# A change to a kernel

A Trainium2 kernel in raw Bass. Each change is traced through the code before it is run; then its result is given, and at the end why.

## The inputs

From the reference program:

~~~python
D_MODEL = 1024
BATCH = 1
SEQ = 512
DEPTH = 1
DEC_BATCH = 8
DEC_SEQ = 4
PAST_LEN = 256
PAGE_SIZE = 128
N_META = 16
EPS = 1e-6
D_FF = 2816
NH_M = 4
DH_M = D_MODEL // NH_M
D_M = NH_M * DH_M
CONV_W = 4
CHUNK_M = 64
NH_D = 8
DH_D = D_MODEL // (2 * NH_D)
DK_D = 2 * DH_D
DV_D = 2 * DH_D
D_D = NH_D * DV_D
ROT_DIM = DH_D // 4
ROPE_THETA = 500000.0
Q_BLOCK = 128
IN_WIDTHS = (D_M, D_M, NH_M, NH_M, NH_D * DK_D, NH_D * DK_D, D_D, D_MODEL, D_MODEL)
N_IN = sum(IN_WIDTHS)
kernel_name = "mlstm_diffattn_gated_hybrid_step"
~~~

The reference program's inputs, by name, type and shape:

~~~text
x_prompt: float32 [1, 512, 1024]
x_sample: float32 [8, 4, 1024]
cache_k: float32 [1, 20, 128, 8, 128]
cache_v: float32 [1, 20, 128, 8, 128]
page_table: int32 [8, 2]
state_C: float32 [1, 8, 4, 256, 256]
state_n: float32 [1, 8, 4, 256]
state_m: float32 [1, 8, 4]
state_conv: float32 [1, 8, 3, 1024]
meta_tokens: float32 [16, 1024]
ffn1_norm: float32 [1, 1024]
ffn1_w_gate: float32 [1, 1024, 2816]
ffn1_w_up: float32 [1, 1024, 2816]
ffn1_w_down: float32 [1, 2816, 1024]
mix_norm: float32 [1, 1024]
w_in: float32 [1, 1024, 7176]
conv_w: float32 [1, 4, 1024]
conv_b: float32 [1, 1024]
w_mq: float32 [1, 4, 256, 256]
w_mk: float32 [1, 4, 256, 256]
w_mv: float32 [1, 4, 256, 256]
b_igate: float32 [1, 4]
b_fgate: float32 [1, 4]
mlstm_norm: float32 [1, 4, 256]
lambda_q1: float32 [1, 64]
lambda_k1: float32 [1, 64]
lambda_q2: float32 [1, 64]
lambda_k2: float32 [1, 64]
subln: float32 [1, 128]
w_proj_a: float32 [1, 1024, 1024]
w_proj_b: float32 [1, 1024, 1024]
w_out: float32 [1, 1024, 1024]
ffn2_norm: float32 [1, 1024]
ffn2_w_gate: float32 [1, 1024, 2816]
ffn2_w_up: float32 [1, 1024, 2816]
ffn2_w_down: float32 [1, 2816, 1024]
final_norm: float32 [1024]
~~~

## The kernel

This version passes the check below. Parts that the changes do not touch are left out, as marked.

~~~python
from contextlib import ExitStack
import numpy as np
import concourse.bass as bass
from concourse import mybir
D = 1024
SEQ, NMETA, NB, DSEQ = 512, 16, 8, 4
PAST, PAGE = 256, 128
DFF = 2816
HM, DHM = 4, 256
HD, DHD = 8, 64
ROT, THETA = 16, 500000.0
EPS = 1e-6
LAMBDA_INIT = 0.2
NP_ = SEQ + NMETA
NS = NB * DSEQ
T = NP_ + NS
H2 = T // 2
DT = D // 128
FT = DFF // 128
KD = FT // 2
# ... lines 21 to 28 left out
EXT = 3 + NP_ + NB * 7
# ... lines 30 to 33 left out
C_BM = C_BLK + NS
C_SEL = C_BM + NB
# ... lines 36 to 39 left out
C_EPS = C_M1 + 1
C_N = C_EPS + 1
# ... lines 42 to 53 left out
    half = ROT // 2
# ... lines 55 to 81 left out
def build(nc, ins, outs, const_ap):
# ... lines 83 to 89 left out
    with ctx:
        cursor = [16512]
        def at(name, shape, dt, offset=None):
            size = int(np.prod(shape[1:])) * 4
            if offset is None:
                offset = cursor[0]
                cursor[0] += (size + 31) // 32 * 32
            return nc.alloc_sbuf_tensor_at(name, shape, dt, offset=offset)
# ... lines 98 to 100 left out
        slots = cursor[0]
# ... lines 102 to 104 left out
        slots_end = cursor[0]
        con = at("con", [128, C_N], f32)
        ones = at("ones", [128, 128], f32)
        gcol = at("gcol", [128, G_N], f32)
        tA = at("tA", [128, T], f32)
        tB = at("tB", [128, T], f32)
        rstd = at("rstd", [128, T], f32)
        small = at("small", [128, 64], f32)
        R = cursor[0]
# ... lines 114 to 123 left out
        TB4 = DT * T * 4
        RQ = R + EXT * DT * 4 + TB4
        E = at("E", [128, DT, EXT], f32, R)
        cc = at("cc", [128, DT, T], f32, R + EXT * DT * 4)
        qm = at("qm", [128, DT, T], f32, RQ)
# ... lines 129 to 131 left out
        RW = RV + 6 * D * 4
        rows = at("rows", [HM, 5, T], f32, RW)
# ... lines 134 to 139 left out
        gw = at("gw", [128, DT, 36], f32, RQ)
        gw_hi = at("gw_hi", [128, DT, 36], f32r, RQ + 1152)
        gw_lo = at("gw_lo", [128, DT, 36], f32r, RQ + 2304)
        sconv = at("sconv", [24, D], f32, RQ + 4096)
        cvt = at("cvt", [128, DT, 27], f32, slots + 24576)
        cvo = at("cvo", [27, D], f32, slots + 24576 + 1024)
        xs = at("xs", [128, DT, NS], f32, slots + 24576 + 1024 + 4096)
        Cb = at("Cb", [128, 4, 2, DHM], f32, slots)
        CT = at("CT", [128, 2, 2, DHM], f32, slots + 8192)
        kwb = at("kwb", [128, NB, DHM], f32, slots + 12288)
        nst = at("nst", [NB, HM, DHM], f32, slots + 20480)
        nrow = at("nrow", [NS, DHM], f32, slots + 24576)
        cpo = at("cpo", [128, 2, DHM], f32, slots + 25600)
        npo = at("npo", [1, D], f32, slots + 27648)
        assert slots + 27648 + 4096 <= slots_end
# ... lines 155 to 160 stand in the diff
               for i in range(3)]
        qz = at("qz", [128, 2, 2, T], f32, R + 2 * TB4 + 4 * NP_ * 4)
        assert (4 * NP_ + 4 * T) * 4 <= TB4
        Qbd = at("Qbd", [128, NB, HD, 64], f32, R + 2 * TB4)
# ... lines 165 to 169 left out
        KT = [[at(f"KT{b}{i}", [128, 4, PAST + NS], f32, o) for i, o in enumerate(where)] for b, where in
              enumerate(((slots + 24576, slots + 24576 + KT4), (R - 256 - 3 * T * 4, RW + 3328)))]
        assert slots + 24576 + 2 * KT4 <= slots_end and KT4 <= 3 * T * 4 and 3328 + KT4 <= 5 * T * 4
        o_hi = at("o_hi", [128, DT, T], f32r, R + TB4)
        o_lo = at("o_lo", [128, DT, T], f32r, R + 2 * TB4)
        m_hi = at("m_hi", [128, DT, T], f32r, R)
        m_lo = at("m_lo", [128, DT, T], f32r, RV)
        assert RW + 5 * T * 4 + 2048 + 64 <= REND, (RW + 5 * T * 4 + 2112, REND)
        assert R + 2 * FT * T * 4 <= REND
        ps = ctx.enter_context(nc.psum_tensor("ps", [128, 8, 512], f32))
# ... lines 180 to 185 left out
        gsub = small[:, 25:26]
# ... lines 187 to 201 left out
        def sem(name):
            return ctx.enter_context(nc.semaphore(name))
# ... lines 204 to 208 left out
        ring_full, ring_act, ring_dve = sem("ring_full"), sem("ring_act"), sem("ring_dve")
        evac = [sem(f"evac{s}") for s in range(2)]
        tile_hi, tile_lo, om_prod = sem("tile_hi"), sem("tile_lo"), sem("om_prod")
# ... lines 212 to 229 left out
        p_qkv = two_tiles("qkv", 3 * DT // 2, win, OFF_QKV)
# ... lines 231 to 244 left out
        def load(sp, p, j, s):
# ... lines 246 to 249 left out
            sp.dma_start(raw[s][:, 0:p.nk, :], panel(p.w[s], p.row[s], p.nk, col)).then_inc(loaded[s], 16)
# ... lines 251 to 254 left out
        def split_lo(v, p, j, s):
            v.wait_ge(hi_done[s], j + p.before)
            v.tensor_tensor(w_lo[s][:, 0:p.nk, :], raw[s][:, 0:p.nk, :],
                            w_hi[s][:, 0:p.nk, :].bitcast(f32), ALU.subtract).then_inc(lo_done[s], 1)
        def product(pe, p, j, s, bank, x_hi, x_lo, k0=0, first=True, last=True):
# ... lines 260 to 268 left out
        def two(bank):
            return ps[:, bank:bank + 2, 0:H2]
        def tok(t):
            return t.rearrange("p (b n) -> p b n", b=2)
        def dyn(t, j):
            return t[:, bass.ds(j, 1), :].rearrange("p o (b n) -> p (o b) n", b=2)
# ... lines 275 to 296 left out
        jobs, first_job = [], {}
# ... lines 298 to 308 left out
        def ring_done(eng, n):
            eng.wait_ge(ring_act if jobs[n] == "a" else ring_dve, jobs[:n + 1].count(jobs[n]))
# ... lines 311 to 313 left out
        def ring_wait(eng, n):
            eng.wait_ge(ring_full, n + 1)
            return ring_bank(n)
        def wide(bank, rows_, cols):
            return ps[0:rows_, bank:bank + 2, :].rearrange("p b n -> p (b n)")[:, 0:cols]
# ... lines 319 to 324 left out
        stored = sem("stored")
        st_state = [sem(f"st_state{i}") for i in range(4)]
        st_k = [sem(f"st_k{i}") for i in range(2)]
        st_c = sem("st_c")
        ones_ready, lam_row, lam_exp, lam_neg = sem("ones_ready"), sem("lam_row"), sem("lam_exp"), sem("lam_neg")
        sq_ready, sq_used, rstd_ready = sem("sq_ready"), sem("sq_used"), sem("rstd_ready")
        xt_ready, xhi_ready, xlo_done = sem("xt_ready"), sem("xhi_ready"), sem("xlo_done")
        gw_zero, ghi, glo, gates_full, gates_read = (sem("gw_zero"), sem("ghi"), sem("glo"), sem("gates_full"),
                                                     sem("gates_read"))
        xs_ready, cvt_ready, conv_ready, c_ready = sem("xs_ready"), sem("cvt_ready"), sem("conv_ready"), sem("c_ready")
        row_arg, row_fun, m_ready = sem("row_arg"), sem("row_fun"), sem("m_ready")
        qs_ready, kwb_ready = sem("qs_ready"), sem("kwb_ready")
# ... lines 337 to 343 stand in the diff
        rot_ready, qz_ready, s_full, max_ready, e_ready = (sem("rot_ready"), sem("qz_ready"), sem("s_full"),
                                                           sem("max_ready"), sem("e_ready"))
        a_ready, at_full, at_ready, o_full, o_ready = (sem("a_ready"), sem("at_full"), sem("at_ready"),
                                                       sem("o_full"), sem("o_ready"))
        qbd_ready, smax_ready, sp_ready = sem("qbd_ready"), sem("smax_ready"), sem("sp_ready")
        osq_ready, ofac_ready, on_ready, ohi_ready = sem("osq_ready"), sem("ofac_ready"), sem("on_ready"), sem("ohi_ready")
        t2 = [tA, tB]
# ... lines 351 to 353 left out
        def _(sp):
            xp = ins["x_prompt"][0]
            sp.dma_start(con[:, :], const_ap[:, 0:C_N]).then_inc(in_c, 16)
# ... lines 357 to 370 left out
            sp.dma_start(vecs[G_SUB:G_SUB + 1, :], ins["subln"]).then_inc(in_small, 16)
# ... lines 372 to 401 left out
            sp.dma_start(conv_prompt[0, 0], cvo[0:3, :]).then_inc(stored, 16)
            sp.dma_start(conv_sample[0].rearrange("b j d -> (b j) d"), cvo[3:27, :]).then_inc(stored, 16)
            sp.wait_ge(m_ready, 1)
            with nc.allow_non_contiguous_dma(reason="a few words"):
                sp.dma_start(m_prompt[0].rearrange("a h -> h a"), mout[:, 0:1]).then_inc(stored, 16)
                sp.dma_start(m_sample[0].rearrange("b h -> h b"), mout[:, 1:9]).then_inc(stored, 16)
            begin(sp, "states")
            sp.wait_ge(stored, 64)
# ... lines 410 to 424 left out
            sp.dma_start(n_sample[0], nst[:, :, :]).then_inc(stored, 16)
            for h in range(HM):
                sp.wait_ge(c_fin, h + 1)
                sp.dma_start(C_prompt[0, 0, h].rearrange("(v p) k -> p v k", p=128), cpo[:, :, :]).then_inc(st_c, 16)
            sp.wait_ge(n_fin, 1)
            sp.dma_start(n_prompt[0].rearrange("a h d -> a (h d)"), npo[:, :]).then_inc(stored, 16)
            for i in range(4):
                sp.wait_ge(st_state[i], 16 * len(pairs) // 4)
            sp.wait_ge(st_c, 16 * HM)
            sp.wait_ge(stored, 16 * 6)
# ... lines 435 to 440 left out
            for part in range(2):
                for i, (t0, n) in enumerate(BLOCKS):
                    ring_done(sp, first_job["rotary"] + 16 + 6 * part + i)
                    if part == 0:
                        dst = v_prompt[0, 0, t0:t0 + n] if i < 5 else v_sample[0].rearrange("b t h d -> (b t) h d")
                        sp.dma_start(dst.rearrange("t h d -> t (h d)"), vtok[0:n, i, :]).then_inc(stored, 16)
# ... lines 447 to 482 left out
            for t in range(5):
                ring_done(sp, first_job["last"] + t)
                if t == 0:
                    sp.dma_start(y_prompt[0, 0:96, :], xtok[16:112, 0, :]).then_inc(stored, 16)
                elif t < 4:
                    sp.dma_start(y_prompt[0, 112 * t - 16:112 * t + 96, :], xtok[:, t, :]).then_inc(stored, 16)
                else:
                    sp.dma_start(y_prompt[0, 432:512, :], xtok[0:80, 4, :]).then_inc(stored, 16)
# ... lines 491 to 493 left out
        def _(pe):
# ... lines 495 to 630 left out
            def state_q(n):
                h, b = pairs[n]
                pe.wait_ge(ct_ready, n + 1)
                for vt in range(2):
                    for kt in range(2):
                        c0 = NS * (2 * h + vt) + DSEQ * b
# ... lines 637 to 639 left out
            for n, (h, b) in enumerate(pairs):
# ... lines 641 to 643 left out
                for vt in range(2):
                    for kt in range(2):
                        c0 = kt * DHM + vt * 128
# ... lines 647 to 660 left out
            for half in range(2):
                mm = pe.matmul(ps[0:NB, 4 + half, :], con[0:NS, C_BM:C_BM + NB],
                               ktok[0:NS, 5, 512 * half:512 * half + 512], start=True, stop=True)
            mm.then_inc(nn_full, 1)
            for h in range(HM):
                if h >= 1:
                    pe.wait_ge(c_fin, h)
                for vt in range(2):
                    for blk in range(5):
                        nt = 128
                        mm = pe.matmul(ps[:, 7, DHM * vt:DHM * vt + DHM],
                                       vtok[0:nt, blk, DHM * h + 128 * vt:DHM * h + 128 * vt + 128],
                                       ktok[0:nt, blk, DHM * h:DHM * h + DHM], start=blk == 0, stop=blk == 4)
# ... lines 674 to 676 left out
                for blk in range(5):
                    nt = BLOCKS[blk][1]
                    mm = pe.matmul(ps[0:1, 4 + half, :], ones[0:nt, 0:1],
                                   ktok[0:nt, blk, 512 * half:512 * half + 512], start=blk == 0, stop=blk == 4)
# ... lines 681 to 697 stand in the diff
                        mm = pe.matmul(out, km[:, 2 * h + k, t0:t0 + nt], qm[:, 2 * h + k, q0:q0 + nq],
                                       start=k == 0, stop=k == 1)
                    return mm
                score(ps[:, 0, 0:SPLIT], 0, 0, SPLIT)
# ... lines 702 to 704 left out
                    nq = NP_ - t0 if blk < 5 else NS
                    pe.wait_ge(p_ready, 6 * h + max(blk - 1, 1))
                    score(ps[0:nt, (blk + 1) % 2, 0:nq], blk, t0, nq).then_inc(sc_full, 1)
                if h >= 1:
# ... lines 709 to 714 stand in the diff
                        if blk == 5:
                            out = ps[:, b + 1, NP_ - SPLIT:T - SPLIT]
                            pe.matmul(out, w, P6[0:nt, WOFF[5]:WOFF[5] + NS], start=False, stop=True,
                                      skip_group_check=True)
# ... lines 719 to 727 left out
                            pe.matmul(ps[:, b, t0:SPLIT], w, P6[0:nt, WOFF[blk]:WOFF[blk] + SPLIT - t0],
                                      start=blk == 0, stop=True, skip_group_check=True)
                        q0 = max(t0, SPLIT)
                        pe.matmul(ps[:, b + 1, q0 - SPLIT:NP_ - SPLIT], w,
# ... lines 732 to 737 stand in the diff
                        mm = pe.matmul(ps[:, half, 0:H2], ones[:, :], tC[:, o, half * H2:(half + 1) * H2],
                                       start=o == 0, stop=o == 1, skip_group_check=True)
                mm.then_inc(ssh_full, 1)
# ... lines 741 to 751 left out
            n = first_job["rotary"]
            for i in range(2 * DT):
                ring_free(pe, n)
                for half in range(2):
                    mm = pe.matmul(ps[:, ring_bank(n) + half, 0:H2], con[:, C_ROT:C_ROT + 128],
                                   qkv[:, i, half * H2:(half + 1) * H2], start=True, stop=True)
# ... lines 758 to 768 left out
            def scores(g):
# ... lines 770 to 779 left out
                for m in range(2):
# ... lines 781 to 788 left out
                    c0 = q0 if i < 4 else 248
# ... lines 790 to 911 left out
        def _(act):
            def copy(out, in_, scale=1.0):
                return act.activation(out, in_, ACT.Copy, scale=scale)
# ... lines 915 to 917 left out
            def norm(r, final=False):
                for i in range(DT):
                    if i >= 2:
                        act.wait_ge(sq_used, DT * r + i - 1)
                    act.activation(t2[i % 2][:, :], X[:, i, :], ACT.Square).then_inc(sq_ready, 1)
                act.wait_ge(sq_used, DT * (r + 1))
                act.activation(tok(rstd[:, :]), two(4), ACT.Ln, bias=con[:, C_EPS:C_EPS + 1],
                               scale=1.0 / D).then_inc(rstd_ready, 1)
                act.wait_ge(rstd_ready, 2 * r + 1)
                act.activation(rstd[:, :], rstd[:, :], ACT.Exp, scale=-0.5).then_inc(rstd_ready, 1)
                if not final:
                    for i in range(DT):
                        act.wait_ge(xt_ready, DT * r + i + 1)
                        copy(xn_hi[:, i, :], t2[i % 2][:, :]).then_inc(xhi_ready, 1)
            def gated(p, func, to_hi):
                act.activation(small[0:1, 60:61], con[0:1, 0:1], func)
                def body(j, q, jn):
# ... lines 935 to 937 left out
                    act.activation(tok(tA[:, :]), two(0), func).then_inc(evac[0], 1)
                    prepare(q, jn, 1)
                    if to_hi is not None:
                        act.wait_ge(evac[1], j + (p.ev0 + 1))
                        copy(dyn(to_hi, j), tok(tB[:, :])).then_inc(tile_hi, 1)
# ... lines 943 to 970 left out
            for i in range(DT):
                if jobs[i] == "a":
                    b = ring_wait(act, i)
                    copy(X[:, i, 0:448], ps[:, b, 0:448])
                    copy(X[:, i, 448:560], ps[:, b + 1, 0:112]).then_inc(ring_act, 1)
            act.wait_ge(lam_row, 1)
            act.activation(lam2[:, 0:2], lam2[:, 0:2], ACT.Exp).then_inc(lam_exp, 1)
# ... lines 978 to 992 left out
            copy(gw_hi[:, :, :], gw[:, :, :]).then_inc(ghi, 1)
            end(act, act_stage)
            begin(act, "xm")
            def xm_out(j):
# ... lines 997 to 999 left out
                copy(e[:, 3 + NP_:EXT].rearrange("p (b s) -> p b s", s=7)[:, :, 3:7],
                     ps[:, 1, NP_ - H2:H2].rearrange("p (b t) -> p b t", t=DSEQ)).then_inc(evac[0], 1)
# ... lines 1002 to 1006 left out
            act.activation(rows[:, 2, :], rows[:, 2, :], ACT.Exp).then_inc(row_fun, 1)
            act.wait_ge(row_fun, 1)
            act.activation(rows[:, 2, :], rows[:, 2, :], ACT.Ln, bias=1.0).then_inc(row_fun, 1)
            act.wait_ge(row_arg, 2)
            act.activation(rows[:, 0, :], rows[:, 0, :], ACT.Exp).then_inc(row_fun, 1)
            act.activation(wrow, wrow, ACT.Exp).then_inc(row_fun, 1)
            for m in range(1, 8):
                if jobs[n + m] == "a":
                    b = ring_wait(act, n + m)
                    nt = BLOCKS[m - 1][1] if m < 7 else 27
                    copy(vtok[0:nt, m - 1, :] if m < 7 else cvo[:, :], wide(b, nt, D)).then_inc(ring_act, 1)
            for h in range(HM + 1):
# ... lines 1019 to 1022 left out
                if h >= 1:
                    for i in (2 * h - 2, 2 * h - 1):
                        b = ring_wait(act, n + 9 + 2 * i)
                        copy(tok(qm[:, i, :]), two(b)).then_inc(ring_act, 1)
                        b = ring_wait(act, n + 10 + 2 * i)
                        copy(tok(km[:, i, :]), two(b), DHM ** -0.5).then_inc(ring_act, 1)
            end(act, act_stage)
            begin(act, "states")
            b = ring_wait(act, first_job["states"])
            copy(nT, ps[:, b, 0:64].rearrange("p (k s) -> p k s", k=2)).then_inc(ring_act, 1)
            for n in range(len(pairs)):
# ... lines 1034 to 1036 left out
                copy(CT[:, n % 2, :, :].rearrange("p a b -> p (a b)"), ps[:, n % 2, :]).then_inc(ct_ready, 1)
            act.wait_ge(iq_full, len(pairs))
            copy(inter.rearrange("p i s -> p (i s)"), ps[:, 6, 0:256])
            for h in range(HM):
                act.wait_ge(cf_full, h + 1)
                if h >= 1:
                    act.wait_ge(st_c, 16 * h)
# ... lines 1044 to 1068 stand in the diff
            begin(act, "om")
            def om_body(j, q, jn):
                for s in range(2):
                    prepare(q, jn, s)
                    act.wait_ge(mm_done[s], j + (p_om.before + 1))
                    act.wait_ge(tile_lo, j * 2 + (s + p_om.lo0))
                    act.activation(tok(t2[s][:, :]), two(2 * s), ACT.Sigmoid).then_inc(evac[s], 1)
                    act.wait_ge(om_prod, j * 2 + (s + 1))
                    copy(dyn(hm_hi, j * 2 + s), tok(t2[s][:, :])).then_inc(ohi_ready, 1)
# ... lines 1078 to 1082 left out
            plain(p_qkv, lambda j: copy(dyn(qkv, j * 2), two(0)).then_inc(evac[0], 1))
            end(act, act_stage)
            begin(act, "rotary")
            for m in range(12):
                n = first_job["rotary"] + 16 + m
                if jobs[n] == "a":
                    blk = m % 6
                    nt = BLOCKS[blk][1]
                    b = ring_wait(act, n)
                    if m >= 8:
                        act.wait_ge(st_k[blk % 2], 16 * (blk // 2))
                    copy(vtok[0:nt, blk, :] if m < 6 else kout[0:nt, blk % 2, :], wide(b, nt, D)).then_inc(ring_act, 1)
            end(act, act_stage)
            begin(act, "attend")
            for g in range(5 * HD + 3):
                if g < 5 * HD:
# ... lines 1099 to 1104 left out
                    for m in range(2):
# ... lines 1106 to 1109 left out
                        e = act.activation(dst, src, ACT.Exp, bias=rowmax[0:nq, c + m:c + m + 1],
                                           accum_out=rowsum[0:nq, c + m:c + m + 1])
                    e.then_inc(e_ready, 1)
                if 2 <= g < 5 * HD + 2:
                    at_copy(*divmod(g - 2, 5))
                if g >= 3 and (g - 3) % 5 == 4:
                    h = (g - 3) // 5
                    act.wait_ge(o_full, h + 1)
                    copy(qkv[:, h, 0:SPLIT], ps[:, 6, 0:SPLIT])
                    copy(qkv[:, h, SPLIT:NP_], ps[:, 7, 0:NP_ - SPLIT]).then_inc(o_ready, 1)
            end(act, act_stage)
            begin(act, "sample")
            for b in range(NB):
                n = score_job(b)
                for g in range(2):
                    bank = ring_wait(act, n + 2 * g)
                    copy(KT[b % 2][0][:, :, 128 * g:128 * g + 128],
                         ps[:, bank, :].rearrange("p (h n) -> p h n", h=4)).then_inc(ring_act, 1)
                act.wait_ge(smax_ready, b + 1)
                if b >= 2:
                    act.wait_ge(ring_full, value_job(b - 2) + 1)
                c = 3 * (b % 2)
                act.activation(Psm[:, b % 2, :], ps[0:64, ring_bank(n + 4), 0:PAST + NS], ACT.Exp,
# ... lines 1133 to 1154 stand in the diff
            begin(act, "b")
            gated(p_b, ACT.Sigmoid, m_hi)
            end(act, act_stage)
            begin(act, "out")
# ... lines 1159 to 1171 left out
            for t in range(5):
                n = first_job["last"] + t
                if jobs[n] == "a":
                    copy(xtok[:, t, :], wide(ring_wait(act, n), 112, D)).then_inc(ring_act, 1)
        @block.vector
        def _(v):
# ... lines 1178 to 1185 left out
            def norm(r, gain, hi0, final=False):
                v.wait_ge(rstd_ready, 2 * r + 2)
                def lo(i):
                    v.wait_ge(xhi_ready, hi0 + i + 1)
                    v.tensor_tensor(xn_lo[:, i, :], t2[i % 2][:, :], xn_hi[:, i, :].bitcast(f32),
                                    ALU.subtract).then_inc(xlo_done, 1)
                for i in range(DT):
# ... lines 1193 to 1195 left out
                    v.scalar_tensor_tensor(out, X[:, i, :], gcol[:, gain + i:gain + i + 1], rstd[:, :],
                                           ALU.mult, ALU.mult).then_inc(xt_ready, 1)
# ... lines 1198 to 1201 left out
            def up(p, lo_of):
                def body(j, q, jn):
# ... lines 1204 to 1207 left out
                    v.tensor_tensor(tok(tB[:, :]), two(2), tok(tA[:, :]), ALU.mult).then_inc(evac[1], 1)
                    prepare(q, jn, 1)
                    v.wait_ge(tile_hi, j + (p.hi0 + 1))
                    v.tensor_tensor(dyn(h_lo, j), tok(tB[:, :]), dyn(h_hi, j).bitcast(f32),
                                    ALU.subtract).then_inc(tile_lo, 1)
                loop(v, p, body)
            def down(p):
                def add(j, e):
                    v.wait_ge(mm_done[1], j * 2 + (e + p.before + 1))
                    v.scalar_tensor_tensor(dyn(X, j * 2 + e), two(2 * e), 0.5, dyn(X, j * 2 + e),
                                           ALU.mult, ALU.add).then_inc(evac[e], 1)
# ... lines 1219 to 1231 left out
            for i in range(DT):
                if jobs[i] == "d":
                    b = ring_wait(v, i)
# ... lines 1235 to 1242 left out
            v.scalar_tensor_tensor(lam2[:, 2:3], lam2[:, 1:2], LAMBDA_INIT, lam2[:, 0:1],
                                   ALU.subtract, ALU.subtract).then_inc(lam_neg, 1)
            b = ring_wait(v, DT)
# ... lines 1246 to 1248 left out
            v.scalar_tensor_tensor(mv, con[0:64, C_M1:C_M1 + 1], neglam[0:64, :], con[0:64, C_M0:C_M0 + 1],
                                   ALU.mult, ALU.add).then_inc(ring_dve, 1)
# ... lines 1251 to 1266 left out
            v.tensor_tensor(gw_lo[:, :, :], gw[:, :, :], gw_hi[:, :, :].bitcast(f32), ALU.subtract).then_inc(glo, 1)
# ... lines 1268 to 1270 left out
            def xm_body(j, q, jn):
# ... lines 1272 to 1277 left out
                v.tensor_copy(e[:, 3 + NP_:EXT].rearrange("p (b s) -> p b s", s=7)[:, :, 3:7],
                              ps[:, 3, NP_ - H2:H2].rearrange("p (b t) -> p b t", t=DSEQ)).then_inc(evac[1], 1)
# ... lines 1280 to 1285 left out
            v.tensor_scalar(tok(r[4]), ps[0:4, 4:6, 0:H2], bgate[:, 0:1], None, ALU.add).then_inc(gates_read, 1)
            v.tensor_copy(tok(r[0]), ps[32:36, 4:6, 0:H2]).then_inc(gates_read, 1)
            es = E[:, :, 3 + NP_:EXT].rearrange("p i (b s) -> p i b s", s=7)
            b = ring_wait(v, n)
# ... lines 1290 to 1299 left out
            v.scalar_tensor_tensor(r[2], r[1], 2.0, r[0], ALU.mult, ALU.subtract).then_inc(row_arg, 1)
# ... lines 1301 to 1318 left out
            v.tensor_tensor(sam(r[0]), sam(r[1]), sam(r[4])[:, :, DSEQ - 1:DSEQ].to_broadcast([HM, NB, DSEQ]),
                            ALU.subtract).then_inc(row_arg, 1)
            v.wait_ge(m_ready, 1)
            v.tensor_scalar(r[3], r[3], -1.0, None, ALU.mult)
            for i in range(DT):
# ... lines 1324 to 1335 left out
                if i == 3:
                    bank = ring_wait(v, n + 8)
# ... lines 1338 to 1342 left out
                    v.tensor_copy(small2[:, 80:208], ps[:, bank + 1, 0:128]).then_inc(ring_dve, 1)
            v.wait_ge(ring_full, n + 25)
            link(v.memset(ktok[:, 4, :], 0.0))
            for blk, (t0, nt) in enumerate(BLOCKS):
                bank = ring_wait(v, n + 25 + blk)
                v.tensor_tensor(ktok[0:nt, blk, :].rearrange("p (h d) -> p h d", h=HM),
                                wide(bank, nt, D).rearrange("p (h d) -> p h d", h=HM),
                                acol[0:nt, blk, 1, :].unsqueeze(2).to_broadcast([nt, HM, DHM]),
                                ALU.mult).then_inc(ring_dve, 1)
# ... lines 1352 to 1359 left out
            for h in range(HM):
                c = v.tensor_tensor(nqs[:, 2 * h:2 * h + 2, :].rearrange("p k (b t) -> p k b t", t=DSEQ),
                                    qs[:, 2 * h:2 * h + 2, :].rearrange("p k (b t) -> p k b t", t=DSEQ),
                                    nT.rearrange("p k (b h) -> p k b h", h=HM)[:, :, :, h:h + 1].to_broadcast([128, 2, NB, DSEQ]),
                                    ALU.mult)
            c.then_inc(qs_ready, 1)
            link(v.tensor_tensor(nst[:, :, :], nst[:, :, :], dec8.unsqueeze(2).to_broadcast([NB, HM, DHM]), ALU.mult))
            for n, (h, b) in enumerate(pairs):
                if b == 0:
                    if h >= 1:
                        v.wait_ge(cu_full, NB * h)
                    v.tensor_tensor(kwb[0:NS, :, :],
                                    ktok[0:NS, 5, DHM * h:DHM * h + DHM].unsqueeze(1).to_broadcast([NS, NB, DHM]),
                                    con[0:NS, C_BM:C_BM + NB].unsqueeze(2).to_broadcast([NS, NB, DHM]),
                                    ALU.mult).then_inc(kwb_ready, 1)
                v.wait_ge(cu_full, n + 1)
                st = Cb[:, n % 4, :, :].rearrange("p a b -> p (a b)")
                v.scalar_tensor_tensor(st, st, wbc[:, h, DSEQ * b + DSEQ - 1:DSEQ * b + DSEQ], ps[:, 2 + n % 2, :],
                                       ALU.mult, ALU.add).then_inc(c_new, 1)
            v.wait_ge(nn_full, 1)
            v.tensor_tensor(nst[:, :, :].rearrange("p h d -> p (h d)"), nst[:, :, :].rearrange("p h d -> p (h d)"),
                            wide(4, NB, D), ALU.add).then_inc(n_new, 1)
            v.wait_ge(nf_full, 1)
# ... lines 1383 to 1397 stand in the diff
                    d = P6[0:nt, WOFF[blk]:WOFF[blk] + nt]
                    c = v.tensor_tensor(d, d, mask, ALU.mult)
                link(c)
                for blk, (t0, nt) in enumerate(BLOCKS):
                    nq_ = NP_ - t0 if blk < 5 else NS
                    v.wait_ge(sc_full, 6 * h + blk + 1)
                    if blk == 0:
                        v.tensor_tensor(P6[:, 0:SPLIT], ps[:, 0, 0:SPLIT], P6[:, 0:SPLIT], ALU.mult)
                        v.tensor_tensor(P6[:, SPLIT:NP_], ps[:, 1, 0:NP_ - SPLIT], P6[:, SPLIT:NP_],
                                        ALU.mult).then_inc(p_ready, 1)
                    else:
# ... lines 1409 to 1415 stand in the diff
                link(c)
                for half, (c0, c1) in enumerate(((0, SPLIT), (SPLIT, T))):
# ... lines 1418 to 1432 stand in the diff
            end(v, dve_stage)
            begin(v, "om")
            def om_body(j, q, jn):
# ... lines 1436 to 1442 stand in the diff
            loop(v, p_om, om_body)
            end(v, dve_stage)
            begin(v, "a_qkv")
            def a_body(j, q, jn):
# ... lines 1447 to 1449 left out
                v.tensor_tensor(dyn(M, j), two(2), tok(tA[:, :]), ALU.mult).then_inc(evac[1], 1)
# ... lines 1451 to 1453 left out
            def qkv_body(j, q, jn):
# ... lines 1455 to 1457 left out
                v.tensor_copy(dyn(qkv, j * 2 + 1), two(2)).then_inc(evac[1], 1)
# ... lines 1459 to 1463 left out
            for i in range(2 * DT):
                bank = ring_wait(v, first_job["rotary"] + i)
                v.tensor_tensor(tok(t2[i % 2][:, :]), two(bank), tok(sin), ALU.mult).then_inc(ring_dve, 1)
                link(v.tensor_tensor(qkv[:, i, :], qkv[:, i, :], cos, ALU.mult))
                v.tensor_tensor(qkv[:, i, :], qkv[:, i, :], t2[i % 2][:, :], ALU.add).then_inc(rot_ready, 1)
            for m in range(12):
                n = first_job["rotary"] + 16 + m
                if jobs[n] == "d":
                    blk = m % 6
                    nt = BLOCKS[blk][1]
                    bank = ring_wait(v, n)
                    if m >= 8:
                        v.wait_ge(st_k[blk % 2], 16 * (blk // 2))
                    v.tensor_copy(vtok[0:nt, blk, :] if m < 6 else kout[0:nt, blk % 2, :], wide(bank, nt, D)).then_inc(ring_dve, 1)
# ... lines 1478 to 1482 left out
            def scaled_q(h):
# ... lines 1484 to 1486 left out
                v.tensor_scalar(qz[64:128, h % 2, 1, 0:NP_], qkv[64:128, h, 0:NP_], DHD ** -0.5, None,
                                ALU.mult).then_inc(qz_ready, 1)
            def combine(g):
# ... lines 1490 to 1497 left out
                v.scalar_tensor_tensor(Pat[g % 3][0:nq_, 0, 0:nk], Pat[g % 3][0:nq_, 1, 0:nk], rinv[0:nq_, c + 1:c + 2],
                                       Pat[g % 3][0:nq_, 0, 0:nk], ALU.mult, ALU.add).then_inc(a_ready, 1)
# ... lines 1500 to 1529 left out
            for b in range(NB + 1):
                if b >= 1:
                    c = 3 * ((b - 1) % 2)
                    ring_done(v, score_job(b - 1) + 4)
                    link(v.reciprocal(srm[:, c + 2:c + 3], srm[:, c + 1:c + 2]))
                    v.tensor_scalar(Psm[:, (b - 1) % 2, :], Psm[:, (b - 1) % 2, :], srm[:, c + 2:c + 3], mv, ALU.mult,
                                    ALU.mult).then_inc(sp_ready, 1)
                if b < NB:
                    n = score_job(b)
                    for g in range(2):
                        bank = ring_wait(v, n + 2 * g + 1)
                        v.tensor_copy(KT[b % 2][1][:, :, 128 * g:128 * g + 128],
                                      ps[:, bank, :].rearrange("p (h n) -> p h n", h=4)).then_inc(ring_dve, 1)
                    bank = ring_wait(v, n + 4)
                    c = 3 * (b % 2)
                    v.reduce_max(srm[:, c:c + 1], ps[0:64, bank, 0:PAST + NS], AX.X, negate=True).then_inc(smax_ready, 1)
                if b >= 1:
                    n = value_job(b - 1)
                    bank = ring_wait(v, n)
                    v.tensor_copy(AT3[:, (b - 1) % 2, 0:2, :], ps[:, bank, 0:64].rearrange("p (g s) -> p g s", g=2))
                    v.tensor_copy(AT3[0:NS, (b - 1) % 2, 2, :], ps[0:NS, bank, 64:96]).then_inc(ring_dve, 1)
                    bank = ring_wait(v, n + 1)
                    v.tensor_copy(qkv[:, 0:DT, NP_ + 4 * b - 4:NP_ + 4 * b],
# ... lines 1553 to 1563 stand in the diff
            begin(v, "b")
            def b_body(j, q, jn):
                prepare(q, jn, 0)
                v.wait_ge(evac[0], j + (p_b.ev0 + 1))
                v.wait_ge(mm_done[1], j + (p_b.before + 1))
                v.wait_ge(tile_lo, j * 2 + p_b.lo0)
                v.tensor_tensor(tok(tB[:, :]), two(2), tok(tA[:, :]), ALU.mult).then_inc(tile_lo, 1)
                v.wait_ge(tile_lo, j * 2 + (p_b.lo0 + 1))
                v.tensor_tensor(tok(tB[:, :]), tok(tB[:, :]), dyn(M, j), ALU.add).then_inc(evac[1], 1)
                prepare(q, jn, 1)
                v.wait_ge(tile_hi, j + (p_b.hi0 + 1))
                v.tensor_tensor(dyn(m_lo, j), tok(tB[:, :]), dyn(m_hi, j).bitcast(f32),
                                ALU.subtract).then_inc(tile_lo, 1)
# ... lines 1577 to 1579 left out
            def wo_body(j, q, jn):
                for s in range(2):
                    prepare(q, jn, s)
                    v.wait_ge(mm_done[s], j + (p_wo.before + 1))
                    v.tensor_tensor(dyn(X, j * 2 + s), two(2 * s), dyn(X, j * 2 + s), ALU.add).then_inc(evac[s], 1)
# ... lines 1585 to 1597 left out
            for t in range(5):
                n = first_job["last"] + t
                if jobs[n] == "d":
                    v.tensor_copy(xtok[:, t, :], wide(ring_wait(v, n), 112, D)).then_inc(ring_dve, 1)
# ... lines 1602 to 1623 left out
~~~

## The check

Each version is built for the chip and then run in the instruction-level simulator with its race detector on. The run must end, and the outputs must be finite and agree with the reference within bounds. A version can fail by a data race, a semaphore race, a deadlock, NaN or inf, wrong values, a read of memory that it has not written, or a refusal by the build. The simulator fills memory that was never written with NaN and refuses most reads of bytes that still belong to an earlier tile.

## Change 1, to the kernel above

~~~diff
--- before.py
+++ after.py
@@ -155,6 +155,11 @@
         hm_hi = at("hm_hi", [128, DT, T], f32r, R)
         hm_lo = at("hm_lo", [128, DT, T], f32r, R + TB4)
         M = at("M", [128, DT, T], f32, RQ + TB4)
+        u4 = at("u4", [128, HM, T], f32, slots + 24576)
+        fac4 = at("fac4", [128, HM, T], f32, RQ + TB4)
+        assert slots + 24576 + HM * T * 4 <= slots_end
+        ofac = at("ofac", [128, HD, T], f32, slots + 2 * KD * 512)
+        assert slots + 2 * KD * 512 + HD * T * 4 <= slots_end
         qkv = at("qkv", [128, 3 * DT, T], f32, R)
         assert R + 3 * TB4 <= RQ + TB4
         Pat = [at(f"Pat{i}", [128, 2, NP_], f32, R + 2 * TB4 + 2 * NP_ * 4 * i if i < 2 else slots + 24576)
@@ -337,7 +342,8 @@
         ct_full, ct_ready, cu_full, c_new, iq_full = sem("ct_full"), sem("ct_ready"), sem("cu_full"), sem("c_new"), sem("iq_full")
         nn_full, n_new, nf_full, n_fin, cf_full, c_fin = (sem("nn_full"), sem("n_new"), sem("nf_full"), sem("n_fin"),
                                                           sem("cf_full"), sem("c_fin"))
-        bc_full, bc_ready, wt_ready, we_ready = sem("bc_full"), sem("bc_ready"), sem("wt_ready"), sem("we_ready")
+        bM_full, bM_ready, bm_full, bm_ready = sem("bM_full"), sem("bM_ready"), sem("bm_full"), sem("bm_ready")
+        wt_ready, we_ready, om_gated = sem("wt_ready"), sem("we_ready"), sem("om_gated")
         sc_full, p_ready, num_full, sqh_ready = sem("sc_full"), sem("p_ready"), sem("num_full"), sem("sqh_ready")
         ssh_full, u_ready, ln_ready, fac_ready, hm_ready = (sem("ssh_full"), sem("u_ready"), sem("ln_ready"),
                                                             sem("fac_ready"), sem("hm_ready"))
@@ -681,17 +687,19 @@
             mm.then_inc(nf_full, 1)
             end(pe, pe_stage)
             begin(pe, "heads")
+            def spread(h, row):
+                for half in range(2):
+                    mm = pe.matmul(ps[:, half, 0:H2], con[0:HM, C_SEL + 128 * h:C_SEL + 128 * h + 128],
+                                   rows[:, row, half * H2:(half + 1) * H2], start=True, stop=True)
+                return mm
             for h in range(HM):
-                if h >= 1:
+                if h == 0:
+                    spread(0, 2).then_inc(bM_full, 1)
+                    pe.wait_ge(bM_ready, 1)
+                else:
                     pe.wait_ge(u_ready, h)
-                for w in range(2):
-                    if w == 1:
-                        pe.wait_ge(bc_ready, 2 * h + 1)
-                    for half in range(2):
-                        mm = pe.matmul(ps[:, half, 0:H2], con[0:HM, C_SEL + 128 * h:C_SEL + 128 * h + 128],
-                                       rows[:, 2 + w, half * H2:(half + 1) * H2], start=True, stop=True)
-                    mm.then_inc(bc_full, 1)
-                pe.wait_ge(bc_ready, 2 * h + 2)
+                spread(h, 3).then_inc(bm_full, 1)
+                pe.wait_ge(bm_ready, h + 1)
                 def score(out, blk, q0, nq):
                     t0, nt = BLOCKS[blk]
                     for k in range(2):
@@ -709,6 +717,8 @@
                     pe.wait_ge(hm_ready, h)
                 for blk, (t0, nt) in enumerate(BLOCKS):
                     pe.wait_ge(p_ready, 6 * h + blk + 1)
+                    if blk == 5 and h + 1 < HM:
+                        spread(h + 1, 2).then_inc(bM_full, 1)
                     for o in range(3):
                         w = vtok[0:nt, blk, DHM * h + 128 * o:DHM * h + 128 * o + 128] if o < 2 else ones[0:nt, :]
                         b = 2 + 2 * o
@@ -732,6 +742,8 @@
                                   P6[0:nt, WOFF[blk] + q0 - t0:WOFF[blk] + NP_ - t0],
                                   start=blk == 0, stop=True, skip_group_check=True)
                 mm.then_inc(num_full, 1)
+                if h + 1 < HM:
+                    pe.wait_ge(bM_ready, h + 2)
                 for o in range(2):
                     pe.wait_ge(sqh_ready, 2 * h + o + 1)
                     for half in range(2):
@@ -1044,25 +1056,26 @@
                 copy(cpo[:, :, :].rearrange("p a b -> p (a b)"), ps[:, 7, :]).then_inc(c_fin, 1)
             end(act, act_stage)
             begin(act, "heads")
+            act.wait_ge(bM_full, 1)
+            copy(tok(tA[:, :]), two(0)).then_inc(bM_ready, 1)
             for h in range(HM):
-                act.wait_ge(bc_full, 2 * h + 1)
-                if h >= 1:
-                    act.wait_ge(hm_ready, h)
-                copy(tok(tA[:, :]), two(0)).then_inc(bc_ready, 1)
-                act.wait_ge(bc_full, 2 * h + 2)
-                act.activation(tok(rstd[:, :]), two(0), ACT.Exp).then_inc(bc_ready, 1)
+                act.wait_ge(bm_full, h + 1)
+                act.activation(tok(rstd[:, :]), two(0), ACT.Exp).then_inc(bm_ready, 1)
                 act.wait_ge(wt_ready, h + 1)
                 act.activation(P6[:, 0:WOFF[4]], P6[:, 0:WOFF[4]], ACT.Exp)
                 act.activation(P6[0:16, WOFF[4]:WOFF[5]], P6[0:16, WOFF[4]:WOFF[5]], ACT.Exp)
                 act.activation(P6[0:NS, WOFF[5]:], P6[0:NS, WOFF[5]:], ACT.Exp).then_inc(we_ready, 1)
+                if h + 1 < HM:
+                    act.wait_ge(bM_full, h + 2)
+                    copy(tok(tA[:, :]), two(0)).then_inc(bM_ready, 1)
                 act.wait_ge(num_full, h + 1)
                 for o in range(2):
                     act.activation(tC[:, o, 0:SPLIT], ps[:, 2 + 2 * o, 0:SPLIT], ACT.Square)
                     act.activation(tC[:, o, SPLIT:T], ps[:, 3 + 2 * o, 0:T - SPLIT], ACT.Square).then_inc(sqh_ready, 1)
-                act.wait_ge(u_ready, h + 1)
-                act.activation(rstd[:, :], rstd[:, :], ACT.Ln).then_inc(ln_ready, 1)
-                act.wait_ge(ln_ready, h + 1)
-                act.activation(rstd[:, :], rstd[:, :], ACT.Exp, scale=-0.5).then_inc(fac_ready, 1)
+            act.wait_ge(u_ready, HM)
+            act.activation(u4[:, :, :], u4[:, :, :], ACT.Ln).then_inc(ln_ready, 1)
+            act.wait_ge(ln_ready, 1)
+            act.activation(fac4[:, :, :], u4[:, :, :], ACT.Exp, scale=-0.5).then_inc(fac_ready, 1)
             for s in range(2):
                 split_hi(act, p_om, 0, s)
             end(act, act_stage)
@@ -1133,22 +1146,23 @@
                                bias=srm[:, c:c + 1], accum_out=srm[:, c + 1:c + 2]).then_inc(ring_act, 1)
             end(act, act_stage)
             begin(act, "subln")
-            for h in range(HD + 1):
-                if h < HD:
+            for half in range(2):
+                for h in range(4 * half, 4 * half + 4):
                     if h >= 2:
                         act.wait_ge(ring_full, first_job["subln"] + h - 1)
                     act.activation(t2[h % 2][:, :], qkv[:, h, :], ACT.Square).then_inc(osq_ready, 1)
+                for h in range(4 * half, 4 * half + 4):
+                    bank = ring_wait(act, first_job["subln"] + h)
+                    act.activation(tok(ofac[:, h, :]), two(bank), ACT.Ln, bias=con[:, C_EPS:C_EPS + 1],
+                                   scale=1.0 / 128).then_inc(ring_act, 1)
+            for h in range(HD):
+                ring_done(act, first_job["subln"] + h)
+                act.activation(ofac[:, h, :], ofac[:, h, :], ACT.Exp, scale=-0.5).then_inc(ofac_ready, 1)
                 if h >= 1:
-                    m = h - 1
-                    bank = ring_wait(act, first_job["subln"] + m)
-                    if m >= 1:
-                        act.wait_ge(on_ready, m)
-                    act.activation(tok(rstd[:, :]), two(bank), ACT.Ln, bias=con[:, C_EPS:C_EPS + 1],
-                                   scale=1.0 / 128).then_inc(ring_act, 1)
-                    ring_done(act, first_job["subln"] + m)
-                    act.activation(rstd[:, :], rstd[:, :], ACT.Exp, scale=-0.5).then_inc(ofac_ready, 1)
-                    act.wait_ge(on_ready, m + 1)
-                    copy(o_hi[:, m, :], qkv[:, m, :]).then_inc(xhi_ready, 1)
+                    act.wait_ge(on_ready, h)
+                    copy(o_hi[:, h - 1, :], qkv[:, h - 1, :]).then_inc(xhi_ready, 1)
+            act.wait_ge(on_ready, HD)
+            copy(o_hi[:, HD - 1, :], qkv[:, HD - 1, :]).then_inc(xhi_ready, 1)
             for s in range(2):
                 split_hi(act, p_b, 0, s)
             end(act, act_stage)
@@ -1383,15 +1397,15 @@
             v.tensor_copy(npo[:, :], wide(4, 1, D)).then_inc(n_fin, 1)
             end(v, dve_stage)
             begin(v, "heads")
-            for h in range(HM):
-                v.wait_ge(bc_ready, 2 * h + 1)
-                if h >= 1:
-                    v.wait_ge(num_full, h)
+            def weight_arg(h):
+                v.wait_ge(bM_ready, h + 1)
                 for blk, (t0, nt) in enumerate(BLOCKS):
                     nq_ = NP_ - t0 if blk < 5 else NS
                     c = v.tensor_scalar(P6[0:nt, WOFF[blk]:WOFF[blk] + nq_], tA[0:nt, t0:t0 + nq_],
                                         acol[0:nt, blk, 0, h:h + 1], 0.0, ALU.add, ALU.min)
                 c.then_inc(wt_ready, 1)
+            weight_arg(0)
+            for h in range(HM):
                 v.wait_ge(we_ready, h + 1)
                 for blk, (t0, nt) in enumerate(BLOCKS):
                     mask = con[0:nt, C_CAUSAL:C_CAUSAL + nt] if blk < 5 else con[0:NS, C_BLK:C_BLK + NS]
@@ -1409,7 +1423,9 @@
                         p = P6[0:nt, WOFF[blk]:WOFF[blk] + nq_]
                         v.tensor_tensor(p, ps[0:nt, (blk + 1) % 2, 0:nq_], p, ALU.mult).then_inc(p_ready, 1)
                 v.wait_ge(num_full, h + 1)
-                v.wait_ge(bc_ready, 2 * h + 2)
+                if h + 1 < HM:
+                    weight_arg(h + 1)
+                v.wait_ge(bm_ready, h + 1)
                 for half, (c0, c1) in enumerate(((0, SPLIT), (SPLIT, T))):
                     c = v.scalar_tensor_tensor(rstd[:, c0:c1], ps[:, 6 + half, 0:c1 - c0], -1.0, rstd[:, c0:c1],
                                                ALU.mult, ALU.max)
@@ -1418,15 +1434,18 @@
                     c = v.tensor_tensor(rstd[:, c0:c1], ps[:, 6 + half, 0:c1 - c0], rstd[:, c0:c1], ALU.max)
                 link(c)
                 link(v.scalar_tensor_tensor(rstd[:, :], rstd[:, :], EPS, rstd[:, :], ALU.mult, ALU.mult))
-                v.wait_ge(ssh_full, h + 1)
-                v.scalar_tensor_tensor(tok(rstd[:, :]), two(0), 1.0 / DHM, tok(rstd[:, :]),
-                                       ALU.mult, ALU.add).then_inc(u_ready, 1)
-                v.wait_ge(fac_ready, h + 1)
                 for o in range(2):
+                    v.wait_ge(sqh_ready, 2 * h + o + 1)
                     g = gcol[:, G_ML + 2 * h + o:G_ML + 2 * h + o + 1]
                     for half, (c0, c1) in enumerate(((0, SPLIT), (SPLIT, T))):
-                        c = v.scalar_tensor_tensor(qm[:, 2 * h + o, c0:c1], ps[:, 2 + 2 * o + half, 0:c1 - c0], g,
-                                                   rstd[:, c0:c1], ALU.mult, ALU.mult)
+                        c = v.tensor_scalar(qm[:, 2 * h + o, c0:c1], ps[:, 2 + 2 * o + half, 0:c1 - c0], g, None, ALU.mult)
+                    if o == 0:
+                        if h == 0:
+                            v.wait_ge(st_c, 16 * HM)
+                            v.wait_ge(stored, 16 * 6)
+                        v.wait_ge(ssh_full, h + 1)
+                        v.scalar_tensor_tensor(tok(u4[:, h, :]), two(0), 1.0 / DHM, tok(rstd[:, :]),
+                                               ALU.mult, ALU.add).then_inc(u_ready, 1)
                 c.then_inc(hm_ready, 1)
             for s in range(2):
                 split_lo(v, p_om, 0, s)
@@ -1436,7 +1455,9 @@
                 for s in range(2):
                     prepare(q, jn, s)
                     v.wait_ge(evac[s], j + (p_om.ev0 + 1))
-                    v.tensor_tensor(tok(t2[s][:, :]), tok(t2[s][:, :]), dyn(qm, j * 2 + s), ALU.mult).then_inc(om_prod, 1)
+                    v.tensor_tensor(tok(t2[s][:, :]), tok(t2[s][:, :]), dyn(qm, j * 2 + s), ALU.mult).then_inc(om_gated, 1)
+                    v.wait_ge(om_gated, j * 2 + (s + 1))
+                    v.tensor_tensor(tok(t2[s][:, :]), tok(t2[s][:, :]), dyn(fac4, j), ALU.mult).then_inc(om_prod, 1)
                     v.wait_ge(ohi_ready, j * 2 + (s + 1))
                     v.tensor_tensor(dyn(hm_lo, j * 2 + s), tok(t2[s][:, :]), dyn(hm_hi, j * 2 + s).bitcast(f32),
                                     ALU.subtract).then_inc(tile_lo, 1)
@@ -1553,11 +1574,14 @@
                                   ps[:, bank, 0:32].rearrange("p (h t) -> p h t", t=DSEQ)).then_inc(ring_dve, 1)
             end(v, dve_stage)
             begin(v, "subln")
-            for m in range(HD):
-                v.wait_ge(ofac_ready, m + 1)
-                v.scalar_tensor_tensor(qkv[:, m, :], qkv[:, m, :], gsub, rstd[:, :], ALU.mult, ALU.mult).then_inc(on_ready, 1)
-                v.wait_ge(xhi_ready, 2 * DT + m + 1)
-                v.tensor_tensor(o_lo[:, m, :], qkv[:, m, :], o_hi[:, m, :].bitcast(f32), ALU.subtract)
+            for h in range(HD + 1):
+                if h < HD:
+                    v.wait_ge(ofac_ready, h + 1)
+                    v.scalar_tensor_tensor(qkv[:, h, :], qkv[:, h, :], gsub, ofac[:, h, :], ALU.mult,
+                                           ALU.mult).then_inc(on_ready, 1)
+                if h >= 1:
+                    v.wait_ge(xhi_ready, 2 * DT + h)
+                    v.tensor_tensor(o_lo[:, h - 1, :], qkv[:, h - 1, :], o_hi[:, h - 1, :].bitcast(f32), ALU.subtract)
             for s in range(2):
                 split_lo(v, p_b, 0, s)
             end(v, dve_stage)
~~~

### Trace

1. Hunks in order.
 - Layout: new `u4` (slots+24576), `fac4` (RQ+TB4, where `M` lies) and `ofac` (slots+2*KD*512), with two asserts.
 - Semaphores: `bc_*` becomes `bM_*` and `bm_*`; `om_gated` is added.
 - PE heads: `spread`; row 2 of head h+1 goes into banks 0 and 1 during block 5 of head h; a `bM_ready` wait precedes the ssh matmuls.
 - ACT heads: the tA copy for h+1 moves earlier; Ln and Exp move after the loop, over `u4` and `fac4`.
 - ACT subln: squares and Ln in halves of four, Exp into `ofac`, copies to `o_hi` one head later.
 - DVE heads: `weight_arg(h+1)` moves into head h; `qm` gets num*g only; `u4` is written after DMA waits.
 - DVE om: a second multiply by `fac4`.
 - DVE subln: reads `ofac`; `o_lo` lags one head.

2. Space. T = 528+32 = 560. `u4` is 4*560*4 = 8960 bytes, ending at slots+33536. The unchanged assert `slots + 24576 + 2 * KT4 <= slots_end`, with KT4 = 4*288*4 = 4608, gives slots_end of at least slots+33792. `ofac` runs from 11264 to 11264+17920 = 29184. Both asserts hold. `fac4` is 8960 bytes inside the 17920 of `M`. Three semaphores more than before; the total is not printed, but the growth is small.

3. Banks 0 and 1, head 0. PE issues `spread(0, 2)` (bM_full 1); ACT copies to tA (bM_ready 1); PE waits for 1, then `spread(0, 3)` (bm_full 1); ACT Exp to rstd (bm_ready 1); PE waits, then scores. In the product loop at blk 5, PE has waited `p_ready` 6, so DVE has read every score bank. `spread(1, 2)` then writes banks 0 and 1 (bM_full 2), while the open accumulations are in banks 2 to 7; its start flag clears bits only in its own banks. Before the ssh matmuls PE waits `bM_ready` 2, so ACT has read them. DVE reads ssh and raises u_ready 1; PE waits that before `spread(1, 3)`. No overlap is left.

4. Middle trip h=2: bM_full 4 at blk 5, bM_ready 4 before ssh, DVE `weight_arg(3)` waits 4. Last trip h=3: no spread, no wait, no copy. Totals: bM_full 4, bM_ready 4, bm_full 4, bm_ready 4, wt_ready 4. The counts agree.

5. Does ACT overwrite tA while DVE reads it? The copy for h+1 follows `act.wait_ge(wt_ready, h + 1)`, raised by the last tA read of `weight_arg(h)`. So the removed `hm_ready` wait is not needed for `tA`. `P6` is rewritten by `weight_arg(h+1)` only after `v.wait_ge(num_full, h + 1)`, when PE has finished with it.

6. A cycle? ACT waits bM_full h+2, which needs p_ready 6h+6; DVE reaches that from we_ready h+1, which ACT gave just before. DVE then waits bM_ready h+2, which ACT gives before waiting num_full. PE waits bM_ready h+2, then sqh_ready, both from ACT without DVE. DVE then gets sqh_ready and ssh_full. No cycle.

7. rstd: ACT writes it for head h+1 after bm_full h+2, which PE issues after u_ready h+1, raised by DVE's last read of rstd. `tC`: ACT's squares of h+1 follow num_full h+2, later than PE's ssh of h; matmuls complete in program order per the Trainium skill's TensorE page. Both close.

8. Collisions in banks 2 to 7. The Trainium skill's PSUM page makes ACT and DVE reads of one bank at one time an error. DVE now reads banks 2 and 3 for `qm`; `v.wait_ge(sqh_ready, 2 * h + o + 1)` puts that after ACT's squares of that o, ACT being strict FIFO, while ACT is on banks 4 and 5. For o=1 it waits 2h+2. Banks 6 and 7 are read by DVE alone. PE rewrites them after hm_ready h+1, raised on the final `qm` write. `qm` of head h was the score operand, finished before num_full.

9. `u4` memory. It overlaps nrow, cpo (25600), npo (27648) and, if raw, w_hi and w_lo lie in that order as 3*11264 bytes, w_lo. The cpo and npo stores are DMAs: DVE waits `st_c` 16*4 and `stored` 96 before the first write. `stored` has two conv, two m, n_sample and n_prompt: six, so 96 needs them all, and the next printed increments come in the rotary part. SP reaches them without anything from heads. Closed.

10. Can DVE's `split_lo(p_om, 0, s)` destroy `u4` under ACT's read? It waits on `hi_done[s]`, raised by ACT's `split_hi`, which stands after the Exp into `fac4` on a FIFO engine. The printed threshold has no +1, but it already has to order DVE's read of w_hi in that same call, so it must name this panel's increment. No overlap.

11. `fac4` memory: line 129-131 tensors are left out; km may lie at RQ+TB4. ACT writes after `u_ready` HM, which follows ssh_full 4, so every PE read in heads is complete. DVE reads `fac4` in om after `evac[s]`, raised by a Sigmoid that stands after the Exp on ACT; the unused `fac_ready` costs nothing. `M` is written later by DVE itself, behind its drain at the end of om.

12. om values. Tile j*2+s belongs to head j; `dyn(fac4, j)` gives [128,2,280], head j for trips 0 to 3. om_gated counts j*2+s+1 and orders the in-place second multiply after the first. The product is gate*num*g*fac, the same expression in another order. `u4` Ln then Exp at -0.5 is per element as before, ordered by ln_ready 1.

13. subln ring. Squares 0 to 3: h=3 waits ring_full for job 1; PE needs at most job 0's and 1's squares. Then jobs 0 to 3 are evacuated in order, and h=4 waits job 2. With any ring of two or more pairs nothing waits backwards. ring_act is incremented in job order. Exp h waits ring_done of job h, so Ln has landed.

14. `ofac` life. It covers the presumed w_hi and KT[0][0] up to 29184. Its first write follows subln job 0 on PE, behind the sample matmuls that read KT. ACT's `split_hi(p_b)` follows `on_ready` HD, raised by DVE's last `ofac` read. Other slot users in the sample part are left out. DVE h=1: ofac_ready 2, then xhi_ready 2*DT+1, given by ACT after on_ready 1; h=8 waits 2*DT+8, given by the final copy. No cycle, and o_hi and o_lo use the same index.

15. Operands: `tensor_scalar` from PSUM with a [P,1] scalar to SBUF, and `scalar_tensor_tensor` with one PSUM input, are legal; all start at partition 0.

16. No fault was found. The riskiest new access is the `u4` write over cpo and npo, closed by `v.wait_ge(st_c, 16 * HM)` and `v.wait_ge(stored, 16 * 6)`. What remains is the left-out slot layout and stage barriers. The forecast is a pass.

Verdict before the run: it passes the check (chance of passing: 87 in 100).

### Result

The version passed the check.

## Why change 1 passed

A near version failed with a data race:

~~~text
RaceCondition: Single-core race (core 0)
WRITE(u4_103) without proper synchronization with prior op READ(cpo_98) that updates st_c to 64, but this WRITE only waited on st_c >= 48. The prior op is SDMA packets on HWDGE queue of SP (qSPDynamicHW) engines 0,1,2,3,4,5,6,7,8,9,10,11,12,13,14,15 (#172 on engine 0).
Prior Instruction I-373 :  SP DMACopy wait:S[c_fin]>=4 out=[dt.float32@out_4_set+196608:[[256, 128], [32768, 2], [1, 256]]] in=[dt.float32@cpo_98_set:[[512, 128], [256, 2], [1, 256]]] queue=qSPDynamicHW mode=Copy oob_is_err=True cce_op=AluOpType.bypass single_packet=False ant_dge_precooked=True  update:S[st_c]+=16
[cut]
~~~

From that version to this one:

~~~diff
--- before.py
+++ after.py
@@ -1441,4 +1441,7 @@
                         c = v.tensor_scalar(qm[:, 2 * h + o, c0:c1], ps[:, 2 + 2 * o + half, 0:c1 - c0], g, None, ALU.mult)
                     if o == 0:
+                        if h == 0:
+                            v.wait_ge(st_c, 16 * HM)
+                            v.wait_ge(stored, 16 * 6)
                         v.wait_ge(ssh_full, h + 1)
                         v.scalar_tensor_tensor(tok(u4[:, h, :]), two(0), 1.0 / DHM, tok(rstd[:, :]),
~~~

The place most easily broken is the new buffer `u4` at `slots + 24576`. It is 4*560*4 = 8960 bytes long, so it covers `cpo` at `slots + 25600` and `npo` at `slots + 27648`, the sources of the last state stores. Those stores are DMAs issued by SP, and DVE's earlier work does not order its write after their reads.

The lines that keep it right are `v.wait_ge(st_c, 16 * HM)` and `v.wait_ge(stored, 16 * 6)`, placed at h == 0 before the first `u4` write. The near version differs only by lacking these waits. Its message names the pair: the write of `u4_103` against the read of `cpo_98` by I-373, which waits `c_fin` >= 4 and brings `st_c` to 64, while the write was ordered only behind `st_c` >= 48. That 48 fits ACT's `act.wait_ge(st_c, 16 * h)` at h = 3, which covers three of the four stores. 16*4 = 64 covers the last.

The `stored` wait does the same for `npo`: two conv, two m, `n_sample` and `n_prompt` make six, or 96. The message shows only the `cpo` pair; a race on `npo` without that wait is likely, not run. The rule, that a DMA is done at its full count, is in the Trainium skill's DMA page; the message shows one case of it, 48 waited for where the last store brings `st_c` to 64.

On a chip. No chip run of this version is shown, and a pass in the simulator leaves that open.

The trace in hindsight. The forecast was right. Step 9 decided it: it found the overlap with `cpo` and `npo` and closed it with the two waits, and step 16 named that access as the riskiest. Its counts recompute: 4*16 = 64 and 6*16 = 96. Steps 3 to 6 recount correctly: four increments each of `bM_full`, `bM_ready`, `bm_full`, `bm_ready` and `wt_ready`. Steps 9, 11, 13 and 14 rested partly on left-out lines: the places of w_hi, w_lo and km, the ring's size and the other slot users. Step 10 inferred the `hi_done` threshold's meaning. The pass settles these doubts for the simulator only.

To carry over. When a new buffer is laid over the source of an outgoing DMA, check that each compute write to it is ordered after the completion of every store from the bytes that it covers (here by waits for the full completion counts), since a wait for an earlier store on the same semaphore is not enough.
